# A change to a kernel

A Trainium2 kernel in Tile for eight cores. Each change is traced through the code before it is run; then its result is given, and at the end why.

## The inputs

From the reference program:

~~~python
D_MODEL = 1024
BATCH = 1
SEQ = 512
DEPTH = 2
GRID_W = 64
CTX_LEN = 256
EPS = 1e-6
D_BRANCH = D_MODEL // 2
N_BRANCH = 3
HEAD_DIM = 64
ATT_HEADS = D_BRANCH // HEAD_DIM
ATT_KV_HEADS = ATT_HEADS // 4
WINDOW = 128
ATT_BLOCK = 128
ROPE_BASE = 10000.0
HG_DK = 128
HG_HEADS = D_BRANCH // HG_DK
HG_DV = D_BRANCH // HG_HEADS
HG_CHUNK = 64
MLP_CHUNK = 128
MLP_GROUP_DIM = 128
MLP_GROUPS = D_BRANCH // MLP_GROUP_DIM
D_FF = -(-8 * D_MODEL // (3 * 256)) * 256
IN_SPLITS = (ATT_HEADS * HEAD_DIM, ATT_KV_HEADS * HEAD_DIM, ATT_KV_HEADS * HEAD_DIM,
             D_BRANCH, D_BRANCH, D_BRANCH, D_BRANCH, D_BRANCH,
             D_BRANCH, D_BRANCH, N_BRANCH * D_MODEL)
D_IN = sum(IN_SPLITS)
kernel_name = "hybrid_gated_parallel_dit_block"
_drawn_inputs = setup_float32
def setup_float32(seed: int = 0) -> dict:
    key = jax.random.key(0)
    ks = jax.random.split(key, 24)
    nrm = lambda k, shape, s: jax.random.normal(k, shape, jnp.float32) * s
    D = D_MODEL
    return {
        'x': nrm(ks[0], (BATCH, SEQ, D), 1.0),
        'c': nrm(ks[1], (BATCH, D), 1.0),
        'ctx': nrm(ks[2], (BATCH, CTX_LEN, D), 1.0),
        'c_ctx': nrm(ks[3], (D,), 1.0),
        'w_ada': nrm(ks[4], (DEPTH, D, 6 * D), 0.5 * D ** -0.5),
        'b_ada': nrm(ks[5], (DEPTH, 6 * D), 0.02),
        'norm1_g': 1.0 + nrm(ks[6], (DEPTH, D), 0.02),
        'norm2_g': 1.0 + nrm(ks[7], (DEPTH, D), 0.02),
        'w_in': nrm(ks[8], (DEPTH, D, D_IN), D ** -0.5),
        'attn_sink': nrm(ks[9], (DEPTH, ATT_HEADS), 1.0),
        'hg_lb_logits': nrm(ks[10], (DEPTH, 2, D_BRANCH), 1.0),
        'hg_norm_g': 1.0 + nrm(ks[11], (DEPTH, D_BRANCH), 0.02),
        'mlp_v_norm_g': 1.0 + nrm(ks[12], (DEPTH, D_BRANCH), 0.02),
        'mlp_v_norm_b': nrm(ks[13], (DEPTH, D_BRANCH), 0.02),
        'mlp_ws': nrm(ks[14], (DEPTH, MLP_GROUPS, MLP_CHUNK, MLP_CHUNK), MLP_CHUNK ** -0.5),
        'mlp_bs': 1.0 + nrm(ks[15], (DEPTH, MLP_GROUPS, MLP_CHUNK), 0.02),
        'w_branch': nrm(ks[16], (DEPTH, N_BRANCH, D_BRANCH, D), D_BRANCH ** -0.5),
        'w_out': nrm(ks[17], (DEPTH, D, D), D ** -0.5),
        'w_ffn_gate': nrm(ks[18], (DEPTH, D, D_FF), D ** -0.5),
        'w_ffn_up': nrm(ks[19], (DEPTH, D, D_FF), D ** -0.5),
        'w_ffn_down': nrm(ks[20], (DEPTH, D_FF, D), D_FF ** -0.5),
        'final_norm_g': 1.0 + nrm(ks[21], (D,), 0.02),
    }
def setup_float32(seed=0):
    import zlib
    import numpy as np
    out = dict(_drawn_inputs(seed))
    spreads = {}
    factors = {'ctx': 3.551,
     'norm1_g': 5.764,
     'norm2_g': 6.793,
     'attn_sink': 8.0,
     'hg_lb_logits': 8.0,
     'hg_norm_g': 8.0,
     'mlp_v_norm_g': 8.0,
     'mlp_v_norm_b': 8.0,
     'mlp_bs': 8.0,
     'final_norm_g': 2.743}
    for name, (base, spread) in spreads.items():
        noise = np.random.default_rng([zlib.crc32(name.encode()), seed]).standard_normal(out[name].shape)
        drawn = base * np.exp(spread * noise) if base else spread * noise
        out[name] = __import__('jax').numpy.asarray(drawn.astype(out[name].dtype))
    for name, factor in factors.items():
        out[name] = (out[name] * factor).astype(out[name].dtype)
    return out
def setup_inputs():
    return {k: jnp.asarray(v).astype(jnp.bfloat16) for k, v in setup_float32(0).items()}
~~~

## The kernel

This version passes the check below. Parts that the changes do not touch are left out, as marked.

~~~python
import numpy as np
import ml_dtypes
import concourse.bass as bass
from concourse import mybir
BF = mybir.dt.bfloat16
F32 = mybir.dt.float32
ALU = mybir.AluOpType
ACT = mybir.ActivationFunctionType
AX = mybir.AxisListType
G8 = [list(range(8))]
ALL = ("core_a", "core_b", "hbm")
EPS = 1e-6
UMAX = float(2.0 ** 62)
def input_shard_spec():
    return {
        "x": (None, ALL, None),
        "ctx": (None, ALL, None),
# ... lines 18 to 26 left out
def _consts():
    i = np.arange(128)
    I, Pp = i[:, None], i[None, :]
# ... lines 30 to 72 left out
    rows, cols = (t // 64).astype(np.float32), (t % 64).astype(np.float32)
# ... lines 74 to 76 left out
    for base, pos in ((0, rows), (32, cols)):
# ... lines 78 to 83 left out
def kernel(tc, ins, outs):
    nc = tc.nc
    pid = nc.partition_id()
    d_dir = pid % 2
    d_hd = pid // 2
    d_kv = pid // 4
# ... lines 90 to 97 left out
    with st:
        P1 = st.enter_context(tc.sbuf_pool(name="p1", bufs=1))
# ... lines 100 to 102 left out
        def bank(name, tag, dt=F32):
            return PS.tile([128, 512 if dt == F32 else 1024], dt, name=name, tag=tag, bufs=2)
        def bank2(name):
            return PS.tile([128, 2, 512], F32, name=name, tag="sp", bufs=1)
# ... lines 107 to 110 left out
        def hold(dma, on):
            if on is not None:
                tc.add_manual_dep(dma.ins, on.ins.name, mybir.DependencyInfo(mybir.DependencyClass.Sync, mybir.DependencyReason.DATA),
                                  reason="exchange first")
        mm = nc.tensor.matmul
        V = nc.vector
        A_ = nc.scalar
# ... lines 118 to 124 left out
        nc.sync.dma_start(out=xrow[64:96, :], in_=ins["ctx"][0])
# ... lines 126 to 128 left out
        A_.dma_start(out=misc[:, 256:640], in_=misc_d[:, 256:640])
        A_.dma_start(out=vrow[0:8, :], in_=ins["c"][0].rearrange("(k p) -> k p", p=128))
        A_.dma_start(out=vrow[8:16, :], in_=ins["c_ctx"][:].rearrange("(k p) -> k p", p=128))
        A_.dma_start(out=vrow[16:18, :], in_=ins["b_ada"][0, bass.ds(pid * 256, 256)].rearrange("(k p) -> k p", p=128))
        A_.dma_start(out=vrow[18:34, :], in_=ins["norm1_g"][:].rearrange("l (k p) -> (l k) p", p=128))
# ... lines 134 to 138 left out
        def load_ada(key, on=None):
# ... lines 140 to 142 left out
            hold(nc.sync.dma_start(out=w[:], in_=v[:, :, bass.ds(c0 + pid * (nb * 128), nb * 128)]), on)
            wada[key] = w
        load_ada("a")
        brow = P1.tile([1, 772], BF, name="brow", tag="vn")
        wR = [None, None]
        wA = [None, None]
        wG = [None, None]
        def cols(l, dst, off, n, on=None):
            v = ins["w_in"][l].rearrange("(k p) n -> p k n", p=128)
            hold(nc.sync.dma_start(out=dst, in_=v[:, :, bass.ds(off, n)]), on)
        def load_winR(l, on=None):
# ... lines 154 to 165 stand in the diff
            cols(l, wt[:, :, 320:384], 3328 + pid * 64, 64, on)
            wA[l] = wt
        def load_winG(l, on=None):
            wt = P1.tile([128, 8, 384], BF, name=f"winG{l}", tag="winG")
            cols(l, wt[:], 4352 + pid * 384, 384, on)
            wG[l] = wt
        load_winR(0)
        nc.sync.dma_start(out=wrow[32:36, :], in_=ins["b_ada"][0, bass.ds(2048 + pid * 512, 512)].rearrange("(k p) -> k p", p=128))
        nc.sync.dma_start(out=wrow[36:42, :], in_=ins["b_ada"][1, bass.ds(pid * 768, 768)].rearrange("(k p) -> k p", p=128))
        nc.sync.dma_start(out=wrow[0:16, :], in_=ins["norm2_g"][:].rearrange("l (k p) -> (l k) p", p=128))
        nc.sync.dma_start(out=wrow[16:24, :], in_=ins["hg_norm_g"][:].rearrange("l (k p) -> (l k) p", p=128))
# ... lines 177 to 190 left out
        def load_br(l, on):
            w = P1.tile([128, 2, 4, 1024], BF, name=f"wbr{l}", tag="SB")
            for i, b in enumerate((0, 2)):
                hold(nc.sync.dma_start(out=w[:, i], in_=ins["w_branch"][l, b].rearrange("(k p) n -> p k n", p=128)), on)
            wbr[l][0], wbr[l][2] = w[:, 0], w[:, 1]
        def load_brc(l, on):
            w2 = P1.tile([128, 4, 1024], BF, name=f"wbc{l}", tag="wbc")
            hold(nc.sync.dma_start(out=w2[:], in_=ins["w_branch"][l, 1].rearrange("(k p) n -> p k n", p=128)), on)
            wbr[l][1] = w2
        def load_wo(l, on):
            w = P1.tile([128, 8, 1024], BF, name=f"wo{l}", tag="SA")
            v = ins["w_out"][l].rearrange("(k p) n -> p k n", p=128)
            for h in range(2):
                hold(nc.sync.dma_start(out=w[:, 4 * h:4 * h + 4], in_=v[:, 4 * h:4 * h + 4]), on)
            wo[l] = w
        def load_wg(l, on):
            w = P1.tile([128, 8, 2, 352], BF, name=f"wg{l}", tag="wg")
            hold(nc.sync.dma_start(out=w[:, :, 0, :], in_=ins["w_ffn_gate"][l].rearrange("(k p) n -> p k n", p=128)), on)
            hold(nc.sync.dma_start(out=w[:, :, 1, :], in_=ins["w_ffn_up"][l].rearrange("(k p) n -> p k n", p=128)), on)
            wg[l] = w
        def load_wd(l, i, on):
            v = ins["w_ffn_down"][l].rearrange("(r x) n -> x r n", r=8)
            M = 128 if i < 2 else 96
            w = P1.tile([128, 8, 1024], BF, name=f"wd{l}_{i}", tag=("SC", "SA", "SB")[i])
            hold(nc.sync.dma_start(out=w[0:M], in_=v[128 * i:128 * i + M]), on)
# ... lines 216 to 226 left out
        def rsqrt(out, in_):
            A_.activation(out, in_, ACT.Ln, bias=epsT[:])
            A_.activation(out, out, ACT.Exp, scale=-0.5)
        SEG = [(0, 64, 0), (64, 96, 1)]
        xT = t1([128, 8, 96], F32, "xT")
        for h in range(2):
            pt = bank(f"xt{h}", "b1", BF)
            for j in range(4):
                k = 4 * h + j
                nc.tensor.transpose(pt[:, j * 96:(j + 1) * 96], xrow[:, k * 128:(k + 1) * 128], ident[0:96, 0:96])
            V.tensor_copy(xT[:, 4 * h:4 * h + 4, :], pt[:, 0:384].rearrange("p (j w) -> p j w", j=4))
        def collect(groups, stream):
# ... lines 239 to 241 left out
            with tc.collective(replica_groups=G8, shared_outs=sync, sems=len(groups), stream=stream) as cc:
                tots = []
                for (sends, acq), rv in zip(groups, cc.sems):
                    tot = 0
                    for (o, i, mode) in sends:
                        if mode == "agk":
                            tot += cc.remote_dma_broadcast_einops(o, i, remote_sem=rv, repeat="R p k n -> S p k R n")
                        elif mode == "ag":
                            tot += cc.remote_dma_broadcast_einops(o, i, remote_sem=rv, repeat="R p f -> S p R f")
                        else:
                            tot += cc.remote_dma_broadcast_einops(o, i, remote_sem=rv, rearrange="R p S f -> S p R f")
                    tots.append(tot)
                for (sends, acq), rv, tot in zip(groups, cc.sems, tots):
                    cc.wait_inc(rv, tot, acquire=acq)
        adaS = [{}, {}]
        adav = {}
        def ada(key):
            l, c0, nb, _, bo_ = ADA[key]
            ps = bank(f"ada{key}", "b1")
            for i in range(nb):
                for k in range(8):
                    mm(ps[:, 2 * i:2 * i + 2], wada[key][:, k, i * 128:(i + 1) * 128], scT[:, k, :], start=(k == 0), stop=(k == 7))
            mine = P1.tile([128, 2 * nb], F32, name=f"adam{key}", tag=f"adam{key}")
            V.tensor_tensor(mine[:].rearrange("p (i w) -> p i w", w=2), ps[:, 0:2 * nb].rearrange("p (i w) -> p i w", w=2),
                            bc(vv(bo_, nb), 2, [128, nb, 2]), ALU.add)
            allv = P1.tile([128, 8, 2 * nb], F32, name=f"adaa{key}", tag=f"adaa{key}")
            collect([([(allv[:], mine[:], "ag")], [allv[:]])], "ada")
            adav[key] = allv[:].rearrange("p r (i w) -> p (r i) w", w=2).rearrange("p (v j) w -> p v j w", j=8)
        def ada_1(key):
# ... lines 271 to 273 left out
            V.scalar_tensor_tensor(A1[:], v[:, 1], 1.0, bc(n1g[l], 2, [128, 8, 2]), ALU.add, ALU.mult)
            adaS[l].update(A1=A1, B1=v[:, 0])
        def ada_2(key):
# ... lines 277 to 280 left out
            V.scalar_tensor_tensor(A2[:], v[:, o + 2], 1.0, bc(n2g[l], 2, [128, 8, 2]), ALU.add, ALU.mult)
# ... lines 282 to 285 left out
        def warm(n):
            pz = bank("pz", "b1")
            for _ in range(n):
                mm(pz[:], ident, lev[:, 0:512], start=True, stop=True)
# ... lines 290 to 296 left out
        def norm_rs(w):
            lo, hi, _ = SEG[w]
            n = hi - lo
            ps = bank("nps", "b1")
            for k in range(8):
                mm(ps[:, 0:n], onesD[:], sqt[w][:, k, :], start=(k == 0), stop=(k == 7))
# ... lines 303 to 317 left out
        def norm_send(w, xa, B):
# ... lines 319 to 321 left out
            for a in range(0, 8, kn):
                V.tensor_tensor(xa[:, a:a + kn], xa[:, a:a + kn], bc(rst[w][:], 1, [128, kn, n]), ALU.mult)
                V.tensor_tensor(hs[:, a:a + kn], xa[:, a:a + kn], bc(B[:, a:a + kn, w], 2, [128, kn, n]), ALU.add)
# ... lines 325 to 336 left out
        pv = bank("pv", "pt", BF)
# ... lines 338 to 345 left out
        A_.activation(cth[:], vv(0, 16), ACT.Exp, scale=-1.0)
        V.tensor_scalar(cth[:], cth[:], UMAX, 1.0, ALU.min, ALU.add)
# ... lines 348 to 351 left out
        ada("a")
# ... lines 353 to 356 left out
        def late_vectors():
            pv = bank("pv", "pt", BF)
# ... lines 359 to 362 left out
        first = None
        def modulate(w, k, eng):
            h_ = hT[w]
            a_, b_ = adaS[0]["A1"][:, k, w:w + 1], adaS[0]["B1"][:, k, w:w + 1]
            if eng == "v":
                return V.tensor_scalar(h_[:, k, :], h_[:, k, :], a_, b_, ALU.mult, ALU.add)
            return A_.activation(h_[:, k, :], h_[:, k, :], ACT.Identity, scale=a_, bias=b_)
        for k in (0, 1, 2, 3, 4):
            first = modulate(0, k, "v")
# ... lines 372 to 374 left out
        def row_consts():
            for (o, n) in ((0, 512), (512, 258)):
                pb = bank("pbc", "b1")
                mm(pb[:, 0:n], ones1[:], brow[0:1, o:o + n], start=True, stop=True)
# ... lines 379 to 384 left out
        load_winA(0, first)
        lev = t1([128, 1153], BF, "lev")
        hold(nc.sync.dma_start(out=lev[:], in_=lev_d[bass.ds(d_dir, 1)].rearrange("a p n -> p (a n)")), first)
        cs = t1([128, 1024], F32, "cs")
        hold(nc.sync.dma_start(out=cs[:], in_=cs_d[:]), first)
        hold(nc.sync.dma_start(out=misc[:, 0:256], in_=misc_d[:, 0:256]), first)
        msk = t1([128, 1024], BF, "msk")
        hold(nc.sync.dma_start(out=msk[:], in_=msk_d[bass.ds(d_dir, 1)].rearrange("a p n -> p (a n)")), first)
        load_winG(0, first)
        load_ada("b", first)
        load_ada("c", first)
# ... lines 396 to 398 left out
        def lower_bound():
            V.tensor_tensor(lbd[:], lbl[0], lbl[1], ALU.subtract)
            A_.activation(lbd[:], lbd[:], ACT.Exp)
            V.tensor_scalar(lbd[:], lbd[:], UMAX, 1.0, ALU.min, ALU.add)
            V.reciprocal(lbv[:], lbd[:])
            V.tensor_scalar(olb[:], lbv[:], -1.0, 1.0, ALU.mult, ALU.add)
        vslot = [i + d_dir * (1 - 2 * i) for i in range(2)] + [2 + i + d_dir * (3 - 2 * i) for i in range(4)]
        QS = 0.5 * 128 ** -0.5
        def layer(l, hx, hc):
            need = l == 0
            S = adaS[l]
            W = 96 if need else 64
            LO = 0 if need else 2
            wr, wa = wR[l], wA[l]
            segs = SEG if need else SEG[:1]
            rv = P1.tile([128, 6, 256], BF, name="rv", tag="rv")
            u = P1.tile([128, 6, 128], F32, name="u", tag="u")
            nl = P1.tile([128, 6, 128], F32, name="nl", tag="nl")
            e1 = P1.tile([128, 6, 128], F32, name="e1", tag="e1")
            kr = P1.tile([128, 6, 128], BF, name="kr", tag="kr")
            nhi = P1.tile([128, 6, 128], BF, name="nhi", tag="nhi")
            mark = {}
            def lhs(tt, k):
                return hc[:, k, 128 * tt:128 * tt + 128] if tt < 2 else hx[:, k, 128 * (tt - 2):128 * (tt - 1)]
            def rowp(tt, tag):
                ps = bank("rowp", tag)
                for t in (tt, tt + 1):
                    o = (t - tt) * 256
# ... lines 427 to 432 stand in the diff
            def rowv(a, b, tag):
                ps = bank("rowv", tag)
                for t in range(a, b):
                    o = (t - a) * 128
                    for k in range(8):
                        mm(ps[:, o:o + 128], lhs(t, k), wr[:, k, 0:128], start=(k == 0), stop=(k == 7))
                V.tensor_copy(rv[:, a:b, 0:128], ps[:, 0:(b - a) * 128].rearrange("p (t n) -> p t n", n=128))
            def fgate(a, b):
                n = b - a
                V.tensor_scalar(u[:, a:b], u[:, a:b], UMAX, None, ALU.min)
# ... lines 443 to 446 left out
                A_.activation(e1[:, a:b], nl[:, a:b], ACT.Exp, scale=-1.0)
                if l == 1:
                    A_.activation(lu[:, 0:n], lu[:, 0:n], ACT.Ln, bias=1.0)
                    V.tensor_tensor(nl[:, a:b], nl[:, a:b], lu[:, 0:n], ALU.subtract)
                    V.tensor_tensor(e1[:, a:b], e1[:, a:b], bc(olb[:], 1, [128, n, 128]), ALU.mult)
                V.tensor_copy(nhi[:, a:b], nl[:, a:b])
                V.tensor_tensor(kr[:, a:b], u[:, a:b], e1[:, a:b], ALU.mult)
            def projx(w_, ct, tag):
                px = bank("px", tag)
                for k in range(8):
                    mm(px[:], w_[:, k, ct * 128:(ct + 1) * 128], hx[:, k, :], start=(k == 0), stop=(k == 7))
                return px
            def projc(w_, ct, tag):
                pc = bank("pc", tag)
                for k in range(8):
                    mm(pc[:, 0:256], w_[:, k, ct * 128:(ct + 1) * 128], hc[:, k, :], start=(k == 0), stop=(k == 7))
                return pc
            rowp(2, "pa")
            if need:
# ... lines 466 to 469 left out
            rowp(4, "pt")
            fgate(2, 6)
            rowp(0, "pa")
# ... lines 473 to 476 left out
            def qsilu(ps, a, b):
                A_.activation(tq[:, a:b], ps[:, 0:b - a], ACT.Tanh, scale=0.5)
                V.scalar_tensor_tensor(qT[:, a:b], tq[:, a:b], 1.0, ps[:, 0:b - a], ALU.add, ALU.mult)
            qsilu(projx(wa, 1, "b1"), 256, 768)
            rowv(2, 6, "pt")
            if need:
                qsilu(projc(wa, 1, "b1"), 0, 256)
            rowv(0, 2, "pt")
            if need:
                row_consts()
                late_vectors()
            nsink = P1.tile([128, 1], F32, name="nsink", tag="nsink")
            V.tensor_scalar(nsink[:], sinkb[l], -1.0, None, ALU.mult)
# ... lines 490 to 500 stand in the diff
            V.tensor_reduce(sv[:, :, 0], cvv, AX.X, ALU.add)
            sta = P1.tile([128, 8, 12], F32, name="sta", tag="sta")
            sqf = P1.tile([128, 6, 64], F32, name="sqf", tag="scr3", bufs=2)
            V.tensor_tensor(sqf[:], cvv, cvv, ALU.mult)
            V.tensor_reduce(sv[:, :, 1], sqf[:], AX.X, ALU.add)
            collect([([(sta[:], stt[:], "ag")], [sta[:]])], "stat")
            px = projx(wa, 0, "pa")
            xc = P1.tile([128, 512], BF, name="xc", tag="xc")
            xs = P1.tile([128, 512], BF, name="xs", tag="xs")
            V.tensor_tensor(xc[:], px[:], cs[:, 0:512], ALU.mult)
            V.tensor_tensor(xs[:], px[:], cs[:, 512:1024], ALU.mult)
            kT = P1.tile([128, 768], BF, name="kT", tag="kT")
            for (a, b) in ((2, 6), (0, 2)) if need else ((2, 6),):
                pk = bank("pk", "b1", BF)
                for tt in range(a, b):
                    nc.tensor.transpose(pk[:, (tt - a) * 128:(tt - a + 1) * 128], kr[:, tt, :], ident)
                A_.copy(kT[:, a * 128:b * 128], pk[:, 0:(b - a) * 128])
            pc = projc(wa, 0, "pt")
            qkc = P1.tile([128, 256], BF, name="qkc", tag="qkc")
            A_.copy(qkc[:], pc[:, 0:256])
            pw = bank("pw", "b1", BF)
# ... lines 522 to 524 left out
            pe_ = bank2("pend")
            mm(pe_[:, 0, :], lev[:, 1024:1152], nhi[:, 2:6, :], start=True, stop=True)
            mm(pe_[:, 1, 0:256], lev[:, 1024:1152], nhi[:, 0:2, :], start=True, stop=True)
            for tt in range(6):
                mm(pe_[:, 1, 256 + tt:257 + tt], nhi[:, tt, :], lev[:, 1152:1153], start=True, stop=True)
            ke = P1.tile([128, 6, 128], BF, name="ke", tag="ke")
            A_.activation(ke[:, 2:6, :], pe_[:, 0, :].rearrange("p (t n) -> p t n", t=4), ACT.Exp, scale=-1.0)
            A_.activation(ke[:, 0:2, :], pe_[:, 1, 0:256].rearrange("p (t n) -> p t n", t=2), ACT.Exp, scale=-1.0)
            Dt = P1.tile([128, 6], F32, name="Dt", tag="Dt")
            A_.activation(Dt[:], pe_[:, 1, 256:262], ACT.Exp, scale=-1.0)
            V.tensor_tensor(ke[:], ke[:], kr[:], ALU.mult)
# ... lines 536 to 538 left out
            for dst, o, tg in ((aq, 0, "b1"), (ak, 128, "pa")):
                pr = bank("pr", tg)
                mm(pr[0:64, :], misc[:, o:o + 64], xc[:], start=True, stop=False)
                mm(pr[0:64, :], misc[:, o + 64:o + 128], xs[:], start=False, stop=True)
                A_.copy(dst[:], pr[0:64, :])
            pr = bank("pr", "pt")
            mm(pr[0:64, 0:256], misc[:, 128:192], qkc[:], start=True, stop=True)
            A_.copy(akc[:], pr[0:64, 0:256])
            ag_src = P1.tile([64, 8, 2, W], BF, name=f"ag_src{W}", tag="ag_src")
            c_src = P1.tile([128, 8, W], BF, name=f"c_src{W}", tag="c_src")
            o_src = P1.tile([128, 8, W], BF, name=f"o_src{W}", tag="o_src")
            g_src = P1.tile([128, 8, 3, W], BF, name=f"g_src{W}", tag="g_src")
            g_d = P1.tile([128, 8, 3, W], BF, name=f"g_d{W}", tag="g_d")
            o_d = P1.tile([128, 8, W], BF, name=f"o_d{W}", tag="o_d")
            ag_d = P1.tile([128, 9, 2, W], BF, name=f"ag_d{W}", tag="ag_d")
# ... lines 554 to 579 stand in the diff
                A_.copy(cuT[64:128, t0:t0 + n], ps[64:128, 0:n])
                A_.activation(tb[:, t0:t0 + n], ps[0:64, 0:n], ACT.Tanh, scale=0.5)
                V.scalar_tensor_tensor(ag_src[:, :, 1, lo:hi], tb[:, t0:t0 + n].rearrange("p (s w) -> p s w", s=8), 1.0,
                                       ps[0:64, 0:n].rearrange("p (s w) -> p s w", s=8), ALU.add, ALU.mult)
            def f_gate(b, c):
                ps = projc(wG[l], b, "b1") if c else projx(wG[l], b, "b1")
                n, lo, hi = (256, 64, 96) if c else (512, 0, 64)
                A_.activation(g_src[:, :, b, lo:hi], ps[:, 0:n].rearrange("p (s w) -> p s w", s=8), ACT.Tanh, scale=0.5)
            def mlp_norm():
                sm = P1.tile([128, 6, 2], F32, name="sm", tag="sm")
                V.tensor_reduce(sm[:].rearrange("p t w -> p (t w)"), sta[:].rearrange("p r f -> p f r"), AX.X, ALU.add)
                V.tensor_scalar(sm[:], sm[:], 1.0 / 512, None, ALU.mult)
                var = P1.tile([128, 6], F32, name="var", tag="var")
                V.tensor_tensor(var[:], sm[:, :, 0], sm[:, :, 0], ALU.mult)
                V.tensor_tensor(var[:], sm[:, :, 1], var[:], ALU.subtract)
                V.tensor_scalar(var[:], var[:], 0.0, EPS, ALU.max, ALU.add)
                nc.gpsimd.tensor_tensor(var[:], var[:], nhalf[:].to_broadcast([128, 6]), ALU.pow)
                mark["sm"], mark["var"] = sm, var
            def mlp_norm2():
                sm, var = mark["sm"], mark["var"]
# ... lines 600 to 605 stand in the diff
                mark["vnb"] = vnb
            def mlp_out():
                vnb = mark["vnb"]
                for (a, b, lo, hi) in ((2, 6, 0, 64), (0, 2, 64, 96)) if need else ((2, 6, 0, 64),):
                    n = b - a
                    pm = bank("pm", "pt")
                    for tt in range(a, b):
                        mm(pm[64:128, (tt - a) * 128:(tt - a + 1) * 128], vnb[:, tt, :], wsT[:], start=True, stop=True)
                    def evac(a=a, b=b, lo=lo, hi=hi, n=n, pm=pm):
                        mt = P1.tile([128, 4, 128], BF, name="mt", tag="mt")
                        V.tensor_tensor(mt[64:128, 0:n, :], pm[64:128, 0:n * 128].rearrange("p (t n) -> p t n", n=128),
                                        bc(bsb[l][64:128], 1, [64, n, 128]), ALU.add)
# ... lines 618 to 622 left out
            def hg_args(tt):
                E = P2.tile([128, 8, 128], BF, name="E", tag="E")
                EQ = P2.tile([128, 8, 128], BF, name="EQ", tag="EQ")
                EK = P2.tile([128, 7, 128], BF, name="EK", tag="EK")
                qc = qT[:, tt * 128:(tt + 1) * 128]
                kc = kT[:, tt * 128:(tt + 1) * 128]
                for h in range(2):
                    pa = bank("parg", "pa")
                    mark["args"] = mm(pa[:], nhi[:, tt, :], lev[:, 512 * h:512 * h + 512], start=True, stop=True)
                    A_.activation(E[:, 4 * h:4 * h + 4].rearrange("p a n -> p (a n)"), pa[:], ACT.Exp, scale=-1.0)
                    V.tensor_tensor(EQ[:, 4 * h:4 * h + 4], E[:, 4 * h:4 * h + 4], bc(qc, 1, [128, 4, 128]), ALU.mult)
                    m = 4 - h
                    V.tensor_tensor(EK[:, 4 * h:4 * h + m], E[:, 4 * h:4 * h + m], bc(kc, 1, [128, m, 128]), ALU.mult)
                EQs[tt], EKs[tt] = EQ, EK
            def hg_att(tt):
                EQ, EK = EQs[tt], EKs[tt]
                qc = qT[:, tt * 128:(tt + 1) * 128]
                kc = kT[:, tt * 128:(tt + 1) * 128]
                att = P2.tile([128, 8, 128], BF, name="att", tag="att")
                for h in range(2):
                    pt = bank("patt", "pt")
                    for a in range(4 * h, 4 * h + 4):
                        mm(pt[:, (a % 4) * 128:(a % 4 + 1) * 128], EK[:, a, :] if a < 7 else kc, EQ[:, a, :] if a < 7 else qc,
                           start=True, stop=True)
                    V.tensor_tensor(att[:, 4 * h:4 * h + 4].rearrange("p a n -> p (a n)"), pt[:], msk[:, 512 * h:512 * h + 512], ALU.mult)
                atts[tt] = att
            def hg_out(tt):
                att, EQ = atts[tt], EQs[tt]
                po = bank("po", "b1")
                for a in range(8):
                    mm(po[:, 0:128], rv[:, tt, 128:256], att[:, a, :], start=(a == 0), stop=False)
                mm(po[:, 0:128], Sin[:, tt, :], EQ[:, 7, :], start=False, stop=True)
                if tt < 2:
                    A_.activation(o_src[:, 4 * tt:4 * tt + 4, 64:96], po[:, 0:128].rearrange("p (s w) -> p s w", s=4), ACT.Copy, scale=QS)
                else:
                    A_.activation(o_src[:, 2 * (tt - 2):2 * (tt - 2) + 2, 0:64], po[:, 0:128].rearrange("p (s w) -> p s w", s=2), ACT.Copy, scale=QS)
# ... lines 659 to 662 left out
            def at_score(qi):
# ... lines 664 to 667 left out
                sp = bank2("sp")
                sf = sp[:].rearrange("p a n -> p (a n)")
                if locs:
# ... lines 671 to 673 left out
                    mm(sf[:, 0:nl_], qa, ak[:, locs[0] * 128:locs[0] * 128 + nl_], start=True, stop=not (ml or mr), skip_group_check=True)
                    if ml:
                        mm(sf[:, 0:128], ident, mleft, start=False, stop=not mr, skip_group_check=True)
                    if mr:
                        mm(sf[:, nl_ - 128:nl_], ident, mright, start=False, stop=True, skip_group_check=True)
                c0 = len(locs) * 128
                for u_ in range(2):
                    mm(sf[:, c0 + 128 * u_:c0 + 128 * u_ + 128], qa, akc[:, 128 * u_:128 * u_ + 128], start=True, stop=True)
# ... lines 682 to 687 left out
            def at_soft(qi, sf, nb, nkk):
# ... lines 689 to 691 left out
                A_.activation(Pm[:, 0:nkk], sf[:, 0:nkk], ACT.Exp, bias=nb[:], scale=0.125, accum_out=den[:])
                A_.activation(es[:], sinkb[l], ACT.Exp, bias=nb[:])
                V.tensor_tensor(den[:], den[:], es[:], ALU.add)
# ... lines 695 to 697 left out
            def at_tr(qi):
                nk = len(locs_of(qi)) + 2
                pp = bank("pp", "b1", BF)
# ... lines 701 to 705 left out
            def at_out(qi):
                j = qi - 2
                tiles = [t + 2 for t in locs_of(qi)] + [0, 1]
                nk = len(tiles)
                po = bank("pao", "b1")
                for a, t in enumerate(tiles):
                    mm(po[0:64, 0:128], rv[:, t, 0:64], PTs[qi][:, a * 128:(a + 1) * 128], start=(a == 0), stop=(a == nk - 1))
                if qi < 2:
                    A_.copy(ag_src[:, 4 * qi:4 * qi + 4, 0, 64:96], po[0:64, 0:128].rearrange("p (s w) -> p s w", s=4))
                else:
# ... lines 716 to 727 stand in the diff
            at_soft(order[0], *at_score(order[0]))
            if need:
                load_wg(0, mark["args"])
                load_br(0, mark["args"])
# ... lines 732 to 739 stand in the diff
                if i == 2:
                    load_wd(l, 0, mark["args"])
                if i in F1:
# ... lines 743 to 750 stand in the diff
                    hg_out(order[i - 1])
# ... lines 752 to 765 stand in the diff
                load_winA(1, None)
            collect([
                ([(ag_d[0:64, 1:9].rearrange("p r b w -> p r (b w)"), ag_src[:].rearrange("p r b w -> p r (b w)"), "a2a"),
                  (ag_d[64:128, 0:8].rearrange("p r b w -> p r (b w)"), ag_src[:].rearrange("p r b w -> p r (b w)"), "a2a"),
                  (c_d[0:64, 1:9], c_src[64:128], "a2a"),
                  (c_d[64:128, 0:8], c_src[64:128], "a2a")], [ag_d[:], c_d[:]]),
                ([(o_d[:], o_src[:], "a2a")], [o_d[:]]),
                ([(g_d[:].rearrange("p r b w -> p r (b w)"), g_src[:].rearrange("p r b w -> p r (b w)"), "a2a")], [g_d[:]]),
            ], "main")
            os_ = P1.tile([128, 4, W], F32, name=f"os{W}", tag="kr")
            osq = P1.tile([128, 4, W], BF, name=f"osq{W}", tag="xc")
# ... lines 777 to 787 left out
            def ro_sum(w):
                lo, hi, _ = SEG[w]
                V.tensor_tensor(os_[:, :, lo:hi], odv[:, :, 0, lo:hi], odv[:, :, 1, lo:hi], ALU.add)
                V.tensor_tensor(osq[:, :, lo:hi], os_[:, :, lo:hi], os_[:, :, lo:hi], ALU.mult)
                V.tensor_tensor(os_[:, :, lo:hi], os_[:, :, lo:hi], bgh[:, :, lo:hi], ALU.mult)
            def ro_rs(w):
                lo, hi, _ = SEG[w]
                n = hi - lo
                ph = bank("ph", "b1")
                phv = ph[:, 0:4 * n].rearrange("p (h w) -> p h w", h=4)
                for h in range(4):
                    mm(phv[:, h], onesH[:], osq[:, h, lo:hi], start=True, stop=True)
                A_.activation(orr[:, :, lo:hi], phv, ACT.Ln, bias=epsT[:])
                A_.activation(orr[:, :, lo:hi], orr[:, :, lo:hi], ACT.Exp, scale=-0.5)
            def ro_b(w):
                lo, hi, _ = SEG[w]
                V.tensor_tensor(bT[:, :, lo:hi], os_[:, :, lo:hi], orr[:, :, lo:hi], ALU.mult)
            gms = {}
            def mg_ac(w, j0, jn, tag):
                lo, hi, _ = SEG[w]
                n = hi - lo
                if w not in gms:
                    gms[w] = P1.tile([128, 2, 8, n], BF, name=f"gm{w}", tag=("nl", "ke")[w])
                gm = gms[w]
                py = bank("pac", tag)
                pyv = py[:, 0:2 * jn * n].rearrange("p (b j w) -> p b j w", b=2, j=jn)
                for j in range(j0, j0 + jn):
                    for b in range(2):
                        for kk in range(4):
                            rhs = (ag_d[:, 2 * kk + 1, 0, lo:hi], c_d[:, 2 * kk + 1, lo:hi])[b]
                            mm(pyv[:, b, j - j0], wbr[l][2 * b][:, kk, j * 128:(j + 1) * 128], rhs, start=(kk == 0), stop=(kk == 3))
                def evac():
                    V.scalar_tensor_tensor(gm[:, 0, j0:j0 + jn], gdv[:, 0, j0:j0 + jn, lo:hi], 1.0, pyv[:, 0], ALU.add, ALU.mult)
                    V.scalar_tensor_tensor(gm[:, 1, j0:j0 + jn], gdv[:, 2, j0:j0 + jn, lo:hi], 1.0, pyv[:, 1], ALU.add, ALU.mult)
                    V.tensor_tensor(gm[:, 0, j0:j0 + jn], gm[:, 0, j0:j0 + jn], gm[:, 1, j0:j0 + jn], ALU.add)
                return evac
            def mg_b(w, tags):
                lo, hi, _ = SEG[w]
                n = hi - lo
                gm = gms[w]
                jn = 8 // len(tags)
                for t_, tg in enumerate(tags):
                    a, b = t_ * jn, t_ * jn + jn
                    py = bank("pyb", tg)
                    pyv = py[:, 0:jn * n].rearrange("p (j w) -> p j w", j=jn)
                    for j in range(a, b):
                        for kk in range(4):
                            mm(pyv[:, j - a], wbr[l][1][:, kk, j * 128:(j + 1) * 128], bT[:, kk, lo:hi], start=(kk == 0), stop=(kk == 3))
                    V.scalar_tensor_tensor(gm[:, 1, a:b], gdv[:, 1, a:b, lo:hi], 1.0, pyv, ALU.add, ALU.mult)
                    V.tensor_tensor(mT[:, a:b, lo:hi], gm[:, 0, a:b], gm[:, 1, a:b], ALU.add)
            def resid(w, views, g):
                lo, hi, _ = SEG[w]
                n = hi - lo
                for (j0, jn, pv_) in views:
                    tmp = P1.tile([128, 8, n], F32, name=f"rt{w}", tag="scr3", bufs=2)
                    V.tensor_tensor(tmp[:, j0:j0 + jn], pv_, bc(g[:, j0:j0 + jn, w], 2, [128, jn, n]), ALU.mult)
                    V.tensor_tensor(xT[:, j0:j0 + jn, lo:hi], xT[:, j0:j0 + jn, lo:hi], tmp[:, j0:j0 + jn], ALU.add)
            def outp(w, nk, pick, g, tags, mid=None):
# ... lines 846 to 848 left out
                for t_, tg in enumerate(tags):
                    p1_ = bank("pwo", tg)
                    v_ = p1_[:, 0:jn * n].rearrange("p (j w) -> p j w", j=jn)
                    for j in range(t_ * jn, t_ * jn + jn):
                        for k in range(nk):
                            lw, rh = pick(j, k)
                            mm(v_[:, j - t_ * jn], lw, rh, start=(k == 0), stop=(k == nk - 1))
# ... lines 856 to 858 left out
            def outp_parts(w, parts, pick, g, tags):
                n = SEG[w][1] - SEG[w][0]
                jn = 8 // len(tags)
                vs = [bank("pwo", tg)[:, 0:jn * n].rearrange("p (j w) -> p j w", j=jn) for tg in tags]
                for pi, (a, b) in enumerate(parts):
                    for t_ in range(len(tags)):
                        for j in range(t_ * jn, t_ * jn + jn):
                            for k in range(a, b):
                                lw, rh = pick(j, k)
                                mm(vs[t_][:, j - t_ * jn], lw, rh, start=(pi == 0 and j == t_ * jn and k == a),
                                   stop=(pi == len(parts) - 1 and k == b - 1), skip_group_check=True)
                        if pi == len(parts) - 1:
                            resid(w, [(t_ * jn, jn, vs[t_])], g)
            def wout(w):
                lo, hi, _ = SEG[w]
                outp(w, 8, lambda j, k: (wo[l][:, k, j * 128:(j + 1) * 128], mT[:, k, lo:hi]), S["g1"], (("pt", "pt"), ("b1",))[w])
# ... lines 875 to 891 stand in the diff
            norm_sq(0)
            if need:
                mg_b(1, ("b1",))
            xa = norm_xa(0, S["A2"])
            norm_rs(0)
            hx2 = norm_send(0, xa, S["B2"])
            hc2 = None
            if need:
                wout(1)
                norm_sq(1)
                xa = norm_xa(1, S["A2"])
                norm_rs(1)
                hc2 = norm_send(1, xa, S["B2"])
            warm(4 if need else 11)
# ... lines 906 to 908 left out
            for (lo, hi, w) in segs:
                n = hi - lo
                N = 8 * n
                hsrc = hx2 if w == 0 else hc2
                f_src = P1.tile([128, 8, 3, n], BF, name=f"f_src{w}", tag=("u", "nhi")[w])
                f_d = P1.tile([128, 8, 2, n], BF, name=f"f_d{w}", tag=("e1", "nlo")[w])
                f_e = P1.tile([128, 8, n], BF, name=f"f_e{w}", tag=("os_e0", "os_e1")[w])
                for i in range(3):
                    M = 128 if i < 2 else 96
                    pg = bank("pg", "pa")
                    pu = bank("pu", "pt")
                    for (pp_, gu) in ((pg, 0), (pu, 1)):
                        for k in range(8):
                            i_ = mm(pp_[0:M, 0:N], wg[l][:, k, gu, i * 128:i * 128 + M], hsrc[:, k, :], start=(k == 0), stop=(k == 7))
                            if ffirst is None and (gu == 1 or not need):
                                ffirst = i_
# ... lines 925 to 927 left out
                    A_.activation(th[0:M, 0:N], pg[0:M, 0:N], ACT.Tanh, scale=0.5)
                    V.scalar_tensor_tensor(th[0:M, 0:N], th[0:M, 0:N], 1.0, pg[0:M, 0:N], ALU.add, ALU.mult)
# ... lines 930 to 933 left out
                if need:
# ... lines 935 to 938 left out
                if need and w == 0:
# ... lines 940 to 943 left out
            def down(w, mid=None):
                def pick(j, n):
                    i, r = n // 8, n % 8
                    M = 128 if i < 2 else 96
                    return wd[l][i][0:M, r, j * 128:(j + 1) * 128], (fds[w][0][0:M, r, i, :] if i < 2 else fds[w][1][0:M, r, :])
                outp(w, 24, pick, S["g2"], (("b1", "b1"), ("pa", "pt"))[w], mid) if need else outp_parts(w, ((0, 16), (16, 24)), pick, S["g2"], ("b1", "b1"))
            down(0)
            if not need:
# ... lines 952 to 960 left out
            hx = res[0]
# ... lines 962 to 965 left out
            return hx, hc
        hx, hc = layer(0, *hT)
        layer(1, hx, hc)
# ... lines 969 to 974 left out
        for h in range(2):
            V.tensor_tensor(fo[:, 4 * h:4 * h + 4], xa[:, 4 * h:4 * h + 4], bc(rst[0][:], 1, [128, 4, 64]), ALU.mult)
            pf = bank("pf", "b1", BF)
# ... lines 978 to 989 left out
~~~

## The check

Each version is built for the chip and then run in the instruction-level simulator with its race detector on. The run must end, and the outputs must be finite and agree with the reference within bounds. A version can fail by a data race, a semaphore race, a deadlock, NaN or inf, wrong values, a read of memory that it has not written, or a refusal by the build. The simulator fills memory that was never written with NaN and refuses most reads of bytes that still belong to an earlier tile. Tile gives a tile its slot at its first write; tiles of one tag take their slots in the order in which the code first writes them, while other ready work may be reordered; a deadlock over slots is found when the kernel is built. The race detector takes semaphore waits and drains, with what follows from them, as order. Queue order serves between TensorE's matmuls and transposes, except in the row-tile case below; on another engine it does not order a compute instruction's write after an earlier compute instruction's read, whatever the distance. It also counts as data races, when nothing orders them, two engines on one PSUM bank and 32-partition quadrant, reads included; two matmuls from different row tiles of one tiling mode into one bank and quadrant; and two Pool instructions in which different Q7 cores both read or both write the same 16 partitions, the cores being counted from each operand's start partition. A wait on an engine's compute instruction covers its earlier compute instructions. Most reads of SBUF or PSUM bytes last written under another tensor's name are refused, padding included.

## Change 1, to the kernel above

~~~diff
--- before.py
+++ after.py
@@ -154,12 +154,17 @@
             wr = P1.tile([128, 8, 384], BF, name=f"winR{l}", tag="winR")
             cols(l, wr[:, :, 256:384], 1280 + d_dir * 512 + d_hd * 128, 128, on)
             cols(l, wr[:, :, 128:256], 2304 + d_hd * 128, 128, on)
-            cols(l, wr[:, :, 64:128], 3840 + pid * 64, 64, on)
-            cols(l, wr[:, :, 0:64], 640 + d_kv * 64, 64, on)
             wR[l] = wr
+            if l == 1:
+                load_winV(l, on)
+        def load_winV(l, on=None):
+            cols(l, wR[l][:, :, 64:128], 3840 + pid * 64, 64, on)
+            cols(l, wR[l][:, :, 0:64], 640 + d_kv * 64, 64, on)
         def load_winA(l, on=None):
             wt = P1.tile([128, 8, 384], BF, name=f"winA{l}", tag="winA")
             cols(l, wt[:, :, 128:256], 768 + d_hd * 128, 128, on)
+            if l == 0:
+                load_winV(l, on)
             cols(l, wt[:, :, 0:64], pid * 64, 64, on)
             cols(l, wt[:, :, 64:128], 512 + d_kv * 64, 64, on)
             cols(l, wt[:, :, 256:320], 2816 + pid * 64, 64, on)
@@ -427,6 +432,8 @@
                     for k in range(8):
                         i_ = mm(ps[:, o:o + 256], lhs(t, k), wr[:, k, 128:384], start=(k == 0), stop=(k == 7))
                         mark.setdefault("first", i_)
+                        if tt < 2:
+                            mark.setdefault("ctx", i_)
                 pv_ = ps[:].rearrange("p (t n) -> p t n", t=2)
                 A_.activation(u[:, tt:tt + 2, :], pv_[:, :, 128:256], ACT.Exp, scale=-1.0)
                 V.tensor_copy(rv[:, tt:tt + 2, 128:256], pv_[:, :, 0:128])
@@ -490,11 +497,11 @@
             if need:
                 load_winR(1, None)
             else:
-                load_br(1, mark["first"])
-                load_wo(1, mark["first"])
-                load_wg(1, mark["first"])
-                load_brc(1, mark["first"])
-                load_winG(1, mark["first"])
+                load_br(1, mark["ctx"])
+                load_wo(1, mark["ctx"])
+                load_winG(1, mark["ctx"])
+                load_brc(1, mark["ctx"])
+                load_wg(1, mark["ctx"])
             stt = P1.tile([128, 12], F32, name="stt", tag="stt")
             sv = stt[:].rearrange("p (t w) -> p t w", w=2)
             cvv = rv[:, :, 64:128]
@@ -554,26 +561,27 @@
             c_d = P1.tile([128, 9, W], BF, name=f"c_d{W}", tag="c_d")
             cuT = P1.tile([128, 768], BF, name="cuT", tag="cuT")
             tb = P1.tile([64, 768], F32, name="tb", tag="scr3", bufs=2)
-            kvp = bank2("kvp")
             kvs = P1.tile([128, 6, 128], F32, name="kvs", tag="scr3", bufs=2)
             Sst = P1.tile([128, 128], F32, name="Sst", tag="Sst")
             Sin = P1.tile([128, 6, 128], BF, name="Sin", tag="Sin")
+            GP = nc.gpsimd
             def states():
-                for tt in range(6):
-                    mm(kvp[:, tt // 4, (tt % 4) * 128:(tt % 4 + 1) * 128], ke[:, tt, :], rv[:, tt, 128:256], start=True, stop=True)
-                V.tensor_copy(kvs[:, 0:4, :], kvp[:, 0, :].rearrange("p (t n) -> p t n", t=4))
-                V.tensor_copy(kvs[:, 4:6, :], kvp[:, 1, 0:256].rearrange("p (t n) -> p t n", t=2))
+                for (a, b) in ((2, 6), (0, 2)):
+                    kvp = bank("kvp", "pt")
+                    for tt in range(a, b):
+                        mm(kvp[:, (tt - a) * 128:(tt - a + 1) * 128], ke[:, tt, :], rv[:, tt, 128:256], start=True, stop=True)
+                    V.tensor_copy(kvs[:, a:b, :], kvp[:, 0:(b - a) * 128].rearrange("p (t n) -> p t n", n=128))
                 for i in range(6):
                     ci = vslot[i]
                     if i == 0:
-                        V.memset(Sst[:], 0.0)
+                        GP.memset(Sst[:], 0.0)
                         if need:
-                            V.memset(Sin[:, bass.ds(ci, 1), :].rearrange("p a n -> p (a n)"), 0.0)
+                            GP.memset(Sin[:, bass.ds(ci, 1), :].rearrange("p a n -> p (a n)"), 0.0)
                     if i > 0 and (need or i >= 2):
-                        V.tensor_copy(Sin[:, bass.ds(ci, 1), :].rearrange("p a n -> p (a n)"), Sst[:])
+                        GP.tensor_copy(Sin[:, bass.ds(ci, 1), :].rearrange("p a n -> p (a n)"), Sst[:])
                     if i < 5:
-                        V.scalar_tensor_tensor(Sst[:], Sst[:], Dt[:, bass.ds(ci, 1)],
-                                               kvs[:, bass.ds(ci, 1), :].rearrange("p a n -> p (a n)"), ALU.mult, ALU.add)
+                        GP.scalar_tensor_tensor(Sst[:], Sst[:], Dt[:, bass.ds(ci, 1)],
+                                                kvs[:, bass.ds(ci, 1), :].rearrange("p a n -> p (a n)"), ALU.mult, ALU.add)
             def f_bgcu(c):
                 ps = projc(wa, 2, "b1") if c else projx(wa, 2, "b1")
                 n, t0, lo, hi = (256, 0, 64, 96) if c else (512, 256, 0, 64)
@@ -600,6 +608,9 @@
                 vn = P1.tile([128, 6, 64], F32, name="vn", tag="vn")
                 V.tensor_tensor(vn[:], cvv, bc(sm[:, :, 0], 2, [128, 6, 64]), ALU.subtract)
                 V.tensor_tensor(vn[:], vn[:], bc(var[:], 2, [128, 6, 64]), ALU.mult)
+                mark["vn"] = vn
+            def mlp_norm3():
+                vn = mark["vn"]
                 V.tensor_tensor(vn[:], vn[:], bc(vgb[l], 1, [128, 6, 64]), ALU.mult)
                 vnb = P1.tile([128, 6, 64], BF, name="vnb", tag="vnb")
                 V.tensor_tensor(vnb[:], vn[:], bc(vbb[l], 1, [128, 6, 64]), ALU.add)
@@ -716,12 +727,12 @@
                     A_.copy(ag_src[:, 2 * j:2 * j + 2, 0, 0:64], po[0:64, 0:128].rearrange("p (s w) -> p s w", s=2))
             if need:
                 F1 = {0: lambda: f_bgcu(0), 1: lambda: f_gate(0, 0), 2: lambda: f_gate(1, 0), 3: lambda: f_gate(2, 0), 4: lambda: f_gate(0, 1)}
-                F2 = {0: lambda: f_bgcu(1), 1: lambda: (ada("b"), ada("c")), 3: mlp_out, 4: lambda: f_gate(1, 1), 5: lambda: f_gate(2, 1)}
+                F2 = {0: lambda: f_bgcu(1), 1: lambda: (ada("b"), ada("c")), 3: mlp_out, 4: lambda: f_gate(1, 1)}
                 order = (2, 3, 4, 5, 0, 1)
                 nrm = 1
             else:
                 F1 = {0: lambda: f_bgcu(0), 1: lambda: f_gate(0, 0), 2: lambda: f_gate(1, 0)}
-                F2 = {2: mlp_out, 3: lambda: f_gate(2, 0)}
+                F2 = {2: mlp_out}
                 order = (2, 3, 4, 5)
                 nrm = 0
             hg_args(order[0])
@@ -732,8 +743,6 @@
                 load_brc(0, mark["args"])
             for i, tt in enumerate(order):
                 last = i == len(order) - 1
-                if i > 0:
-                    hg_args(tt)
                 for p_ in post:
                     p_()
                 post.clear()
@@ -743,8 +752,6 @@
                     F1[i]()
                 if i == 0:
                     states()
-                if i == nrm + 1:
-                    mlp_norm2()
                 at_tr(tt)
                 sc = None if last else at_score(order[i + 1])
                 if i > 0:
@@ -752,14 +759,28 @@
                 hg_att(tt)
                 at_out(tt)
                 if not last:
+                    hg_args(order[i + 1])
                     at_soft(order[i + 1], *sc)
                 if i == nrm:
                     mlp_norm()
+                if i == nrm + 1:
+                    mlp_norm2()
+                if i == nrm + 2:
+                    mlp_norm3()
                 if i in F2:
                     F2[i]()
                 if need and i == 4:
                     ada_2("b")
-            hg_out(order[-1])
+            if need:
+                f_gate(2, 1)
+                hg_out(order[-1])
+            else:
+                px = bank("px", "b1")
+                for k in range(8):
+                    mm(px[:], wG[l][:, k, 256:384], hx[:, k, :], start=(k == 0), stop=(k == 7))
+                    if k == 4:
+                        hg_out(order[-1])
+                A_.activation(g_src[:, :, 2, 0:64], px[:].rearrange("p (s w) -> p s w", s=8), ACT.Tanh, scale=0.5)
             set_ln()
             if need:
                 load_wo(0, mark["first"])
@@ -875,17 +896,19 @@
             ev0 = mg_ac(0, 0, 4, "pt")
             for w in range(len(segs)):
                 ro_pre(w)
-            for w in range(len(segs)):
-                ro_sum(w)
-                ro_rs(w)
+            ro_sum(0)
+            ro_rs(0)
             ev1 = mg_ac(0, 4, 4, "pt")
+            if need:
+                ro_sum(1)
+                ro_rs(1)
+            ro_b(0)
             ev2 = mg_ac(1, 0, 8, "pa") if need else None
-            ro_b(0)
             ev0()
             ev1()
+            mg_b(0, ("pa", "b1"))
             if need:
                 ro_b(1)
-            mg_b(0, ("pa", "b1"))
             if need:
                 ev2()
             wout(0)
~~~

### Trace

1. The hunks in order.
   - `load_winR` keeps columns 128:384 of tag `winR`; `load_winV` writes 0:128, called from `load_winA` for l=0 and from `load_winR` for l=1.
   - `rowp` records `mark["ctx"]`.
   - The layer 1 weight loads hold on that mark and swap `wg` with `winG`.
   - `states` takes PSUM from tag `pt`, not `sp`, and moves the recurrence on `Sst`, `Sin` to Pool.
   - `mlp_norm2` is split, with `mark["vn"]` between the parts.
   - `F2` loses its last gate entries.
   - `hg_args` moves from the head of trip i to the tail of trip i-1.
   - `mlp_norm2` and `mlp_norm3` move to trip tails.
   - The loop tail emits gate 2, for layer 1 with `hg_out` inside the projection.
   - The merge reorders `ro_*`, `mg_ac`, `mg_b`.

2. Are `winR` columns 0:128 written before `rowv` reads `wr[:, k, 0:128]`? For l=0, `load_winR(0)` sets `wR[0]`. Then `load_winA(0, first)` runs before `layer(0, *hT)` and calls `load_winV(0, first)`. Both halves, 0:64 and 64:128, land in the same tile, so Tile sees the read after write. `rowp` reads only 128:384. For l=1, `wR[l] = wr` precedes `load_winV(l, on)`, and `load_winA(1, None)` skips it, so nothing is written twice. `load_winV` is defined before any call that reaches it. The source offsets 3840 and 640 are unchanged.

3. Does `mark["ctx"]` exist in layer 1? `rowp(2)`, `rowp(4)` and `rowp(0, "pa")` are printed at layer level. The last has tt=0 < 2, so the mark is set ahead of `load_br(1, mark["ctx"])`. Could the hold form a cycle? That matmul needs `hc` and `winR1`, whose loads were emitted in layer 0. The slots SB, SA, winG, wbc and wg wait for layer 0 readers, all earlier in the code. None of the held DMAs feeds `rowp(0)`, so no loop arises.

4. `kvp` on `pt`. At i=0 the preceding `pt` tile on printed lines is `pr`, copied out to `akc`. The first trip (2,6) writes 4*128 = 512 fp32, exactly one 2 KiB bank; the second (0,2) writes 256 columns in the other slot. Each matmul has `start=True, stop=True` on its own columns. The Trainium skill's PSUM page says `first_mm` clears bits and not data, so the neighbouring 128 columns keep their values. The copies fill `kvs[:, 2:6]` and `kvs[:, 0:2]`, together all six, and read only written columns. `patt` takes `pt` afterwards, once the copies release it.

5. Pool operands. `GP.memset` writes `Sst` and `Sin`; `GP.tensor_copy` reads `Sst`, fp32, into bf16 `Sin`. `GP.scalar_tensor_tensor` reads `Sst`, `Dt`, `kvs`, all SBUF. `kvp` itself is still read by Vector, so the rule that Pool cannot reach PSUM holds. Is `scalar_tensor_tensor` allowed on Pool? The Trainium skill does not say; nothing printed refutes it, and a Pool `tensor_tensor` is already in the kernel. This remains open as a build risk.

6. Recurrence by hand for d_dir=0: `vslot` = 0,1,2,3,4,5. i=0: `Sst`=0, `Sin[0]`=0 in layer 0, `Sst`=kvs[0]. i=1: `Sin[1]`, then the update. i=5: `Sin[5]`, no update. For d_dir=1: 1,0,5,4,3,2. In layer 1 only i>=2 writes, covering 2..5, the tiles in `order`. The algebra is unchanged.

7. Does Pool order the chain? Copying `Sst` and then overwriting it is write after read on Pool, and program order does not order it under the detector. Every access is a Tile instruction on named tiles, so Tile emits the wait. Every operand starts at partition 0 and spans 128, so the GPSIMD core split, 16 partitions per core, gives each core the same partitions throughout. No two different cores meet on one 16-partition group. `hg_out` on PE reads `Sin` behind a Tile wait.

8. `vn`: layer 0 has nrm=1, so `mlp_norm` at i=1, `mlp_norm2` at 2, `mlp_norm3` at 3, and then `F2[3]` = `mlp_out` in the same trip, after it. Layer 1: 0, 1, 2, and `F2[2]` follows. `vn` and `vnb` are set before being read. The tag `vn` was `brow`'s, read by `row_consts` earlier.

9. `hg_args`. Is a third `EQ` live? In trip i the order is `hg_out(order[i-1])`, `hg_att(order[i])`, then `hg_args(order[i+1])`. At that write `EQ` of i-1 has no reader left; i and i+1 are live. The older order had i-1 and i live, the same two. `EK` of i has been read by `hg_att(i)`. The pool's count is left out, but the demand does not rise. Trip 0 uses the `hg_args(order[0])` ahead of the loop; the last trip skips it under `not last`. At i=2 `mark["args"]` still belongs to order[2].

10. Layer 1 tail. `px` takes one `b1` slot. At k=4 `hg_out` takes the other slot, last held by `pao`, which `A_.copy` has emptied. Five `px` matmuls, then nine `po` matmuls, then three `px`. Different banks, so `po`'s `start` clears nothing of `px`. `po` waits for `att`, `Sin` and the `pao` copy, none needing `px`. The slice 256:384 is ct=2, and the `g_src[:, :, 2, 0:64]` target and scale equal `f_gate(2, 0)`. In layer 0 `f_gate(2, 1)` precedes `collect`, so `g_src` is complete.

11. Merge. `ro_sum(0)`, `ro_rs(0)` precede `ro_b(0)`, and `ro_sum(1)`, `ro_rs(1)` precede `ro_b(1)`, which precedes `mg_b(1)`. `ro_b(0)` precedes `mg_b(0)`, which reads `bT[:, kk, 0:64]`. `ev0`, `ev1` fill `gm[:, 0]` before `mg_b(0)` adds it. Tag `pa`: `pac` for w=1 stays live while `pyb` takes the second slot; `ev2` later frees the first. `pt` holds exactly two `pac` tiles, both freed by `ev0`, `ev1` before `wout(0)`. Layer 1 skips w=1 everywhere.

12. Weighing: no certain fault appears. The riskiest new access is the Pool chain on `Sst` and `Sin`. Its data order is closed by Tile's waits and the equal start partitions of `Sst[:]`, `kvs` and `Sin`; the legality of `GP.scalar_tensor_tensor` is the residual doubt, and would show as a build refusal. The forecast is a pass.

Verdict before the run: it passes the check (chance of passing: 77 in 100).

### Result

The version was refused by the build.

~~~text
ValueError: I-617: Engine Pool is invalid for TensorScalarPtr instruction. Must be DVE. A scalar_tensor_tensor runs only on the Vector engine (DVE), and the compiler refuses the program. Use nc.vector.scalar_tensor_tensor
~~~

## Trying a fix

Step 5 left this open. The build refuses I-617, a `TensorScalarPtr` on Pool; the sole printed case is `GP.scalar_tensor_tensor`, which replaced Vector's update of `Sst`. The Pool `tensor_tensor` is a different instruction and no precedent. Only this update must return to `V`; the Pool memsets and copies can stay.

~~~diff
--- before.py
+++ after.py
@@ -581,6 +581,6 @@
                         GP.tensor_copy(Sin[:, bass.ds(ci, 1), :].rearrange("p a n -> p (a n)"), Sst[:])
                     if i < 5:
-                        GP.scalar_tensor_tensor(Sst[:], Sst[:], Dt[:, bass.ds(ci, 1)],
-                                                kvs[:, bass.ds(ci, 1), :].rearrange("p a n -> p (a n)"), ALU.mult, ALU.add)
+                        V.scalar_tensor_tensor(Sst[:], Sst[:], Dt[:, bass.ds(ci, 1)],
+                                               kvs[:, bass.ds(ci, 1), :].rearrange("p a n -> p (a n)"), ALU.mult, ALU.add)
             def f_bgcu(c):
                 ps = projc(wa, 2, "b1") if c else projx(wa, 2, "b1")
~~~

The update is again the Vector instruction of the passing kernel, so the refusal should not return. `Sst` now alternates between Pool copies and Vector updates; Tile orders both the update behind the copy and the next copy behind the update. No tile or slot is added. The build stopped before the simulator, so a fault in the new `pt` use or the merge could still be hidden. That risk is moderate; a pass is likelier. Chance of passing: 83 in 100.

The patched version passed the check.

The run confirms that with the update on `V` the build accepts the version and the outputs agree; the patched version was not run on a chip. The patch cures the fault. It gives up the recurrence's arithmetic on Pool, where only the memsets and the copies into `Sin` remain, so wherever a Pool copy reads `Sst`, the Vector update that follows waits for it, and the first update waits for the Pool memset. The run tested the other hunks only together.

## Why change 1 failed

The rule is one of instruction and engine: a `scalar_tensor_tensor` has to be issued on Vector. It comes from the build's message. Operands, shapes and waits do not enter into it. In the starting kernel `V.scalar_tensor_tensor` carried the same arithmetic, which protected these lines. `GP.memset` and `GP.tensor_copy` may stay, since the Trainium skill's GPSIMD page lists both among Pool's operations.

The build refuses the version, so no program exists.

The trace in hindsight. Step 5 went wrong. It asked "Is `scalar_tensor_tensor` allowed on Pool?", found no rule, leaned on "nothing printed refutes it, and a Pool `tensor_tensor` is already in the kernel", and left the build risk open. The precedent lacks the per-partition pointer scalar `Dt[:, bass.ds(ci, 1)]`, and legality belongs to each instruction. Step 12 then named the exact risk, "would show as a build refusal", and still forecast a pass.

The printed code gave a hint: every other `scalar_tensor_tensor`, including the removed one, is on `V`, and the only printed compute on Pool before the change was `nc.gpsimd.tensor_tensor`. That alone does not prove the refusal, but it should have lowered the odds well below 77.

Steps 6 and 7 argued the values and the order of a chain that could not be built as written. The patched version ran the values of step 6. Its chain alternates between Pool and Vector, so the all-Pool order of step 7 was not run.

To carry over. When a change moves an instruction to another engine, check that exact instruction on that engine: `scalar_tensor_tensor` is refused on Pool, and a `tensor_tensor` accepted there does not vouch for it.
